# A change to a kernel

A Trainium2 kernel in raw Bass for eight cores. Each change is traced through the code before it is run; then its result is given, and at the end why.

## The inputs

From the reference program:

~~~python
D_MODEL = 1024
BATCH = 8
SEQ = 4096
DEPTH = 1
MEM_LEN = 256
MIX_WIDTH = D_MODEL
CONV_CH = MIX_WIDTH // 2
CONV_WIDTH = 31
CONV_PAD = CONV_WIDTH // 2
HEAD_DIM = 64
ATTN_CH = MIX_WIDTH - CONV_CH
N_Q_HEADS = ATTN_CH // HEAD_DIM
N_KV_HEADS = max(N_Q_HEADS // 4, 1)
KV_CH = N_KV_HEADS * HEAD_DIM
WINDOW = 128
BLOCK = 128
ROPE_THETA = 10000.0
MEM_HEADS = 4
MEM_HEAD_DIM = D_MODEL // MEM_HEADS
D_FF = -(-8 * D_MODEL // (3 * 256)) * 256
IN_COLS = 2 * CONV_CH + ATTN_CH + 2 * KV_CH
EPS = 1e-6
kernel_name = "hybrid_conformer_swa_encoder_block"
def setup_inputs(seed: int = 0) -> dict:
    key = jax.random.key(seed)
    ks = jax.random.split(key, 24)
    L = DEPTH
    def nrm(k, shape, scale):
        return jax.random.normal(k, shape, jnp.float32) * scale
    def gain(k, shape):
        return 1.0 + 0.05 * jax.random.normal(k, shape, jnp.float32)
    return {
        "x": nrm(ks[0], (BATCH, SEQ, D_MODEL), 1.0),
        "mem": nrm(ks[1], (BATCH, MEM_LEN, D_MODEL), 1.0),
        "g_mix": gain(ks[2], (L, D_MODEL)),
        "w_in": nrm(ks[3], (L, D_MODEL, IN_COLS), D_MODEL ** -0.5),
        "b_in": nrm(ks[4], (L, IN_COLS), 0.02),
        "w_dw": nrm(ks[5], (L, CONV_WIDTH, CONV_CH), CONV_WIDTH ** -0.5),
        "b_dw": nrm(ks[6], (L, CONV_CH), 0.02),
        "g_conv_ln": gain(ks[7], (L, CONV_CH)),
        "b_conv_ln": nrm(ks[8], (L, CONV_CH), 0.02),
        "attn_sink": nrm(ks[9], (L, N_Q_HEADS), 0.5),
        "w_out": nrm(ks[10], (L, MIX_WIDTH, D_MODEL), MIX_WIDTH ** -0.5),
        "b_out": nrm(ks[11], (L, D_MODEL), 0.02),
        "g_mem_q": gain(ks[12], (L, D_MODEL)),
        "g_mem_kv": gain(ks[13], (L, D_MODEL)),
        "w_mem_q": nrm(ks[14], (L, D_MODEL, D_MODEL), D_MODEL ** -0.5),
        "w_mem_kv": nrm(ks[15], (L, D_MODEL, 2 * D_MODEL), D_MODEL ** -0.5),
        "w_mem_o": nrm(ks[16], (L, D_MODEL, D_MODEL), D_MODEL ** -0.5),
        "g_ffn": gain(ks[17], (L, D_MODEL)),
        "w_gate": nrm(ks[18], (L, D_MODEL, D_FF), D_MODEL ** -0.5),
        "w_up": nrm(ks[19], (L, D_MODEL, D_FF), D_MODEL ** -0.5),
        "w_down": nrm(ks[20], (L, D_FF, D_MODEL), D_FF ** -0.5),
        "g_final": gain(ks[21], (D_MODEL,)),
    }
~~~

## The kernel

This version passes the check below. Parts that the changes do not touch are left out, as marked.

~~~python
import numpy as np
import concourse.bass as bass
import concourse.mybir as mybir
from concourse.bass_utils import run_bass_kernel_spmd
F32 = mybir.dt.float32
BF16 = mybir.dt.bfloat16
AF = mybir.ActivationFunctionType
ALU = mybir.AluOpType
P = 128
S = 4096
D = 1024
KC = 8
T = 512
NG = S // T
NB = S // P
# ... lines 16 to 19 left out
class Atom:
    __slots__ = ("w", "r")
    def __init__(self):
        self.w = ()
        self.r = []
class Buf:
    def __init__(self, atoms=None, excl=False):
        self.atoms = atoms if atoms is not None else [Atom()]
        self.excl = excl
def bufs(n):
    return [Buf() for _ in range(n)]
class DmaSem:
    def __init__(self, nc, name, group=False):
        self.sem = nc.alloc_semaphore(name)
        self.count = 0
        self.last = None
        self.group = group
class Op:
    __slots__ = ("e", "idx", "fn", "deps", "dma", "me", "waits", "signal", "cost", "nbytes", "n", "slack", "rank", "ready", "left", "succ", "start")
class Sched:
    ENG = ["pe", "act", "dve", "pool", "sp"]
    NEAR = {"pe": 0, "act": 1 << 30, "dve": 1 << 30, "pool": 1 << 30, "sp": 0}
    COST = {"pe": 1.0, "act": 0.6, "dve": 0.69, "pool": 0.6, "sp": 0.1}
    ISSUE = {"sp": 0.32, "act": 0.1, "pool": 0.6}
    LAT = {"pe": 0.3, "act": 0.12, "dve": 0.12, "pool": 0.15, "sp": 0.1}
    def __init__(self, nc):
        self.nc = nc
        self.eng = {"pe": nc.tensor, "act": nc.scalar, "dve": nc.vector, "pool": nc.gpsimd, "sp": nc.sync}
        self.ops = []
        self.bias = 0
        self.sems = {e: nc.alloc_semaphore("prog_" + e) for e in self.ENG}
    def op(self, e, fn, reads=(), writes=(), dma=None, cost=None, nbytes=0, after=(), touch=(), slack=0.0):
        xr = [b for b in reads if b.excl and b not in writes]
        if xr:
            writes = list(writes) + xr
            reads = [b for b in reads if not b.excl]
        deps = set(after)
        for b in reads:
            for a in b.atoms:
                deps.update(a.w)
        for b in writes:
            for a in b.atoms:
                deps.update(a.w)
                deps.update(a.r)
        o = Op()
        o.e = e
        o.fn = fn
        o.dma = dma
        o.cost = self.COST[e] if cost is None else cost
        o.nbytes = nbytes
        o.slack = slack
        o.rank = len(self.ops) + self.bias
        if dma is not None:
            o.cost = self.ISSUE[e]
            if dma.last is not None and not dma.group:
                deps.add(dma.last)
            dma.last = o
        o.deps = deps
        o.waits = []
        o.signal = False
        o.n = len(self.ops)
        self.ops.append(o)
        for b in list(reads) + list(touch):
            for a in b.atoms:
                a.r.append(o)
        for b in writes:
            for a in b.atoms:
                a.w = (o,)
                a.r = []
        return o
    def arrange(self):
        for o in self.ops:
# ... lines 92 to 94 left out
        for o in self.ops:
            for d in o.deps:
                d.succ.append(o)
        free = {e: 0.0 for e in self.ENG}
        queue = {"pool": 0.0, "hw": 0.0}
        wait = {e: [] for e in self.ENG}
        for o in self.ops:
            if o.left == 0:
                wait[o.e].append(o)
        for _ in range(len(self.ops)):
            t, e = min((max(free[e], min(o.ready for o in wait[e])), e) for e in self.ENG if wait[e])
            o = min((o for o in wait[e] if o.ready <= t), key=lambda z: z.rank)
# ... lines 107 to 111 left out
            else:
# ... lines 113 to 116 left out
                queue[q] = t0 + o.nbytes / rate
                end = queue[q] + 2.0
            for s in o.succ:
# ... lines 120 to 122 left out
                if s.left == 0:
                    s.ready += s.slack
                    wait[s.e].append(s)
        self.ops.sort(key=lambda z: (z.start, z.n))
    def finalize(self):
        self.arrange()
        count = {e: 0 for e in self.ENG}
        for o in self.ops:
# ... lines 131 to 138 left out
        targets = set()
        for o in self.ops:
# ... lines 141 to 145 left out
        for o in self.ops:
            if o.dma is None:
                opmap[(o.e, o.idx)] = o
        for o in self.ops:
            kn = known[o.e]
            need = {}
            for dep in sorted(o.deps, key=lambda z: z.n):
# ... lines 153 to 168 left out
            for k, v in need.items():
                o.waits.append((k, v))
                if kn.get(k, -1) < v:
                    kn[k] = v
                if isinstance(k, str):
                    opmap[(k, v)].signal = True
                    sn = snap.get((k, v))
                    if sn is not None:
                        for kk, vv in sn.items():
                            if kn.get(kk, -1) < vv:
                                kn[kk] = vv
# ... lines 180 to 186 left out
        for o in self.ops:
# ... lines 188 to 191 left out
        for o in self.ops:
            eng = self.eng[o.e]
            for k, v in o.waits:
                if isinstance(k, str):
                    eng.wait_ge(self.sems[k], rank[(k, v)])
                else:
                    eng.wait_ge(k.sem, v)
                nw += 1
            ins = o.fn()
            if o.dma is not None:
                ins.then_inc(o.dma.sem, 16)
            elif o.signal:
                ins.then_inc(self.sems[o.e], 1)
        self.stats = dict(n_ops=len(self.ops), n_waits=nw, signals=cnt, end=max(o.start for o in self.ops))
    def final_wait(self, e, dsems):
        eng = self.eng[e]
        for ds in dsems:
            if ds.count > 0:
                eng.wait_ge(ds.sem, ds.count)
NW = 42
WS = 98
NPAD = 15 + S + 35
ARENA_KB = 199
# ... lines 215 to 220 left out
def build_program():
    nc = bass.Bass("TRN2", target_bir_lowering=False)
    sc = Sched(nc)
    def dram_in(name, shape, dt=F32):
        return nc.dram_tensor(name, list(shape), dt, kind="ExternalInput").ap()
    def dram_tmp(name, shape, dt):
        return nc.dram_tensor(name, list(shape), dt, kind="Internal").ap()
    x_d = dram_in("x", [S, D])
    mem_d = dram_in("mem", [MEM, D])
    w_in_d = dram_in("w_in", [P, KC, 1792])
    b_in_d = dram_in("b_in", [1792])
    w_dw_d = dram_in("w_dw", [31, 512])
    b_dw_d = dram_in("b_dw", [512])
    vec_d = dram_in("vecs", [P, 40])
    sink_d = dram_in("attn_sink", [8])
    b_out_d = dram_in("b_out", [D])
    g_fin_d = dram_in("g_final", [D])
    w_out_d = dram_in("w_out", [P, KC * D])
    wmem_d = dram_in("w_memory", [8, P, 4096])
    gu_d = dram_in("w_gate_up", [11, P, 4096])
    wd_d = dram_in("w_down", [2, P, NFC * 512])
    rope_d = dram_in("rope", [NG, P, 4, 2, 64])
    ident_d = dram_in("c_ident", [P, P])
# ... lines 244 to 250 stand in the diff
    s_v = dram_tmp("s_v", [NPAD, 512], BF16)
# ... lines 252 to 258 stand in the diff
    ones_pad = sb("ones_pad", [P, P], BF16)
    bout_pad = sb("bout_pad", [P, D], BF16)
    mask = sb("mask", [P, 384], BF16)
    gfin = sb("gfin", [P, D], F32)
    vecs = sb("vecs_sb", [P, 40], F32)
    vech = sb("vech", [P, 8], F32)
    sink = sb("sink_sb", [P, 8], F32)
    nsink = sb("nsink", [P, 8], F32)
    mhalf = sb("mhalf", [P, 4], F32)
    NSTAT = 8
    stats = [sb("stat%d" % i, [P, 4], F32) for i in range(NSTAT)]
# ... lines 270 to 274 left out
    cb = Buf()
    cb2 = Buf()
    arena = sb("arena", [P, ARENA_KB * 512], BF16)
    atoms = [Atom() for _ in range(ARENA_KB * 2)]
# ... lines 279 to 286 left out
    def reg(off, nkb, dt, *shape):
        return view(off, nkb, dt, shape), Buf(atoms[int(off * 2):int((off + nkb) * 2)])
    def fresh(off, nkb):
        a = Atom()
        for b_ in atoms[int(off * 2):int((off + nkb) * 2)]:
            a.r.extend(b_.w)
            a.r.extend(b_.r)
        a.r = sorted(set(a.r), key=lambda z: z.n)
        return Buf([a])
    NBANK = 8
    banks = [nc.alloc_psum_tensor("bank%d" % i, [P, 512], F32) for i in range(NBANK)]
    bank_b = [Buf(excl=True) for _ in range(NBANK)]
    rot = {}
    flags = {}
    def take(key, lo, n):
        i = rot.get(key, 0)
        rot[key] = i + 1
        k = lo + i % n
# ... lines 305 to 314 left out
    def give_f(bk, bkb):
        free_f.append((bk, bkb))
    def give_p(g, bk, bkb):
        if g or ("late" in flags and not any(bkb is bank_b[i] for i in range(4))):
            free_p.append((bk, bkb))
        else:
            free_a.append((bk, bkb))
    def late_banks():
        flags["late"] = 1
        held = list(free_a)
        free_a.clear()
# ... lines 326 to 338 stand in the diff
        def f():
            ins = None
            n = len(pairs)
            for k, (l, r) in enumerate(pairs):
                ins = nc.tensor.matmul(out_ap, l, r, start=(k == 0), stop=(k == n - 1))
            return ins
        return f
    def tr_group(items):
        def f():
            ins = None
            for o, i_ in items:
# ... lines 350 to 355 left out
    def give_stat(st, stb):
        free_stat.append((st, stb))
# ... lines 358 to 368 left out
    csem = DmaSem(nc, "consts", True)
    csem2 = DmaSem(nc, "consts2", True)
    wst, wst_b = reg(167.5, 2, F32, 512)
    wh, wh_b = reg(165, 1, BF16, 512)
    band, band_b = reg(166, 0.5, BF16, 256)
    bpad, bpad_b = reg(159, 3.5, BF16, 1792)
    zt, zt_b = reg(166.5, 1, BF16, 512)
    w_in = [reg(67 + 3.5 * k, 3.5, BF16, 1792) for k in range(KC)]
    T8 = [reg(42 + 12.5 * k, 12.5, BF16, 64, WS) for k in range(2)]
    NX = 5
    xt = [reg(o_, 4, F32, D) for o_ in (95, 99, 103, 107, 111)]
    xt_sem = [DmaSem(nc, "xt%d" % k) for k in range(NX)]
    ropet = [reg(125 + 2 * k, 2, F32, 4, 2, 64) for k in range(2)]
    rope_sem = [DmaSem(nc, "rope%d" % k) for k in range(2)]
    ORDER = list(range(6)) + [NB, NB + 1] + list(range(6, NB))
    POS = {n: k for k, n in enumerate(ORDER)}
    def load_x(k):
        if k >= len(ORDER):
            return
        n = ORDER[k]
        ap, b_ = xt[k % NX]
        src = x_d[n * P:(n + 1) * P, :] if n < NB else mem_d[(n - NB) * P:(n - NB + 1) * P, :]
        dma("sp", ap, src, [], [b_], xt_sem[k % NX], [wop])
    def load_rope(g):
        ap, b_ = ropet[g % 2]
        dma("sp", ap, rope_d[g], [], [b_], rope_sem[g % 2])
    sc.op("dve", lambda: nc.vector.memset(wst, 0.0), writes=[wst_b])
    wsem = DmaSem(nc, "wdw")
    wop = dma("sp", wst[0:31, :], w_dw_d, [], [wst_b], wsem)
    bsem = DmaSem(nc, "band")
    dma("pool", band, band_d, [], [band_b], bsem)
    i1 = dma("pool", ident[:], ident_d, [], [], csem2)
# ... lines 401 to 410 stand in the diff
    sc.op("dve", lambda: nc.vector.memset(ones_pad[:], 0.0), writes=[cb2])
    sc.op("dve", lambda: nc.vector.memset(ones_pad[0:1, :], 1.0), writes=[cb2])
    sc.op("dve", lambda: nc.vector.memset(bout_pad[:], 0.0), writes=[cb2])
    sc.op("dve", lambda: nc.vector.memset(bpad, 0.0), writes=[bpad_b])
    sc.op("dve", lambda: nc.vector.memset(zt, 0.0), writes=[zt_b])
    i2 = dma("pool", mask[:], mask_d, [], [], csem2)
    bisem = DmaSem(nc, "bi")
    dma("pool", bpad[0:1, :], b_in_d.unsqueeze(0), [], [bpad_b], bisem)
    bosem = DmaSem(nc, "bo")
    dma("pool", bout_pad[0:1, :], b_out_d.unsqueeze(0), [], [cb2], bosem)
    id_b = Buf()
    id_b.atoms[0].w = (i1, i2)
    cb.atoms[0].w = (c1, c2)
    sc.op("dve", lambda: nc.vector.tensor_scalar(vech[:], vecs[:, 32:40], 0.5, None, ALU.mult), reads=[cb], writes=[cb2])
    sc.op("dve", lambda: nc.vector.tensor_scalar(nsink[:], sink[:], -1.0, None, ALU.mult), reads=[cb], writes=[cb2])
    v_tile = bufs(NB)
    v_pad = Buf()
    zsem = DmaSem(nc, "zpad", True)
    z1 = dma("sp", s_v[0:15, :], zt[0:15, :], [zt_b], [], zsem)
    z2 = dma("sp", s_v[15 + S:NPAD, :], zt[0:35, :], [zt_b], [], zsem)
    v_pad.atoms[0].w = (z1, z2)
    bdw = gfin
    gfin_b = Buf()
    bdsem = DmaSem(nc, "bdw")
    dma("sp", bdw[:, 0:512], b_dw_d.partition_broadcast(P), [], [gfin_b], bdsem)
    def build_t(e, get):
        ta, tb_ = T8[e % 2]
        done = []
        for k in range(13):
            n = min(8, WS - 8 * k)
# ... lines 441 to 447 left out
            sc.op("pe", f, reads=[band_b, wh_b], writes=[bkb], cost=0.05 + 0.04 * n)
            src = bk[:, 0:64 * n].rearrange("p (t c) -> p c t", c=64)
            dst = ta[:, :, 8 * k:8 * k + n]
            part = Buf()
            part.atoms[0].r = sorted(set(x_ for a in tb_.atoms for x_ in a.r), key=lambda z: z.n)
            if (k % 2 if e < 2 else k % 3 == 2):
                o = sc.op("dve", lambda src=src, dst=dst: nc.vector.tensor_copy(dst, src), reads=[bkb], writes=[part])
            else:
                o = sc.op("act", lambda src=src, dst=dst: nc.scalar.copy(dst, src), reads=[bkb], writes=[part])
            done.append(o)
# ... lines 458 to 465 stand in the diff
    rtA, rtA_b = reg(129, 2.5, F32, 640)
    rtB, rtB_b = reg(131.5, 2.5, F32, 640)
    qrot = [reg(134 + k, 1, BF16, 512) for k in range(2)]
    krot = [reg(136 + 0.5 * k, 0.5, BF16, P) for k in range(2)]
    tht = [reg(137 + 2 * k, 2, F32, 512) for k in range(2)]
    v2t = [reg(141 + k, 1, BF16, 512) for k in range(3)]
    v2_sem = [DmaSem(nc, "v2s%d" % k) for k in range(3)]
    qst = [reg(144 + 4 * k, 4, BF16, 4, T) for k in range(2)]
    kst = [reg(152 + 2 * k, 2, BF16, 2, T) for k in range(2)]
    vst = [reg(156 + 1.5 * k, 1.5, BF16, 4, 192) for k in range(2)]
    st_sem = [[DmaSem(nc, "st%d_%d" % (a_, k)) for k in range(2)] for a_ in range(3)]
    q_g = bufs(NG)
    k_g = bufs(NG)
    vv_g = bufs(NG)
    for k in range(2):
        sc.op("dve", lambda k=k: nc.vector.memset(kst[k][0], 0.0), writes=[kst[k][1]])
        sc.op("dve", lambda k=k: nc.vector.memset(vst[k][0], 0.0), writes=[vst[k][1]])
    casts = []
    scr_b = {}
# ... lines 485 to 492 stand in the diff
        cast(("gu", m), s_gu[m], gu_d[m])
    WDC = [(0, 8), (8, 16), (16, 22)]
    for u in range(2):
        for m, (c0, c1) in enumerate(WDC):
            cast(("wd", u, m), s_wd[u][:, c0 * 512:c1 * 512], wd_d[u][:, c0 * 512:c1 * 512])
    cast_n = [0]
    def next_cast(after):
        k = cast_n[0]
        if k >= len(casts):
# ... lines 502 to 508 stand in the diff
        if k >= len(ORDER):
            return
        st, stb = next_stat()
        xa, xb = xt[k % NX]
        na, nb_ = xnb[k % NXN]
        sq(xa, xb, na, nb_, st, stb)
        rstd(st, stb)
        scaled(na, nb_, xa, xb, st, stb)
        give_stat(st, stb)
    def a_trans(n, ha, hb, gc):
# ... lines 519 to 525 left out
    a_last = [None]
    def a_proj(n, c0, w):
        ha, hb = hT[n % 2]
        bk, bkb = bank_all()
        pairs = [(ones_pad[:], bpad[:, c0:c0 + w])] + [(ha[:, kc, :], w_in[kc][0][:, c0:c0 + w]) for kc in range(KC)]
        o = sc.op("pe", mm_group(bk[:, 0:w], pairs), reads=[cb2, bpad_b, hb] + [w_[1] for w_ in w_in], writes=[bkb], cost=pe_cost(9, w))
        a_last[0] = o
# ... lines 533 to 557 left out
    def a_qk(n):
# ... lines 559 to 567 left out
        sc.op("act", lambda: nc.scalar.copy(qst[g % 2][0][:, :, ts_], pq[:, 0:4, :]), reads=[bkb], writes=[qst[g % 2][1]])
        sc.op("act", lambda: nc.scalar.copy(kst[g % 2][0][0:64, 0, ts_], pq[0:64, 4, :]), reads=[bkb], writes=[kst[g % 2][1]], cost=0.27)
        sc.op("act", lambda: nc.scalar.copy(kst[g % 2][0][64:P, 1, ts_], pq[64:P, 4, :]), reads=[bkb], writes=[kst[g % 2][1]], cost=0.27)
        if t == 3:
            s_ = g % 2
            dma("sp", s_q[g], qst[s_][0].rearrange("p a n -> p (a n)"), [qst[s_][1]], [q_g[g]], st_sem[0][s_])
            dma("sp", s_k[:, :, g * T:(g + 1) * T], kst[s_][0], [kst[s_][1]], [k_g[g]], st_sem[1][s_])
            dma("sp", s_vv[:, 4 * g:4 * g + 4, :], vst[s_][0], [vst[s_][1]], [vv_g[g]], st_sem[2][s_])
    def a_glu(n):
        ba, bab = a_proj(n, 768, 512)
        bg, bgb = a_proj(n, 1280, 512)
        th, thb = tht[n % 2]
        vv, vvb = v2t[n % 3]
# ... lines 581 to 588 stand in the diff
    vws = [reg(7 * k, 7, BF16, 7, 512) for k in range(6)]
    vw_sem = [DmaSem(nc, "vw%d" % k) for k in range(6)]
    vw_last = [min(NB - 1, (WS * (7 * k + 6) + P - 16) // P) for k in range(6)]
    def load_vw(k):
        r0 = 7 * k * WS
# ... lines 594 to 600 stand in the diff
    mring_sem = [DmaSem(nc, "mring%d" % k) for k in range(5)]
    mslot = (0, 1, 2, 3, 4, 2, 3, 4)
    KmT = view(169, 4, BF16, (KC, MEM))
# ... lines 604 to 613 stand in the diff
        ua, ub = mring[mslot[k // 4]]
        w3 = fit(ua, (KC, 512))
        j = oc % 4
        bk, bkb = bank()
        sc.op("pe", mm_group(bk[:, 0:MEM], [(w3[:, kc, j * P:(j + 1) * P], memT[:, kc, :]) for kc in range(KC)]),
              reads=[ub] + memT_b, writes=[bkb], cost=pe_cost(8, MEM))
# ... lines 620 to 626 stand in the diff
        else:
            m = n - NB
            a_trans(n, memT[:, :, m * P:(m + 1) * P], memT_b[m], 16)
    for k in range(3):
        a_norm(k)
    trans(0)
    for k, n in enumerate(ORDER):
        if k + 1 < len(ORDER):
            trans(ORDER[k + 1])
        if n >= NB:
            a_norm(k + 3)
            load_x(k + NX)
# ... lines 639 to 641 left out
        bq, bqb = a_proj(n, 0, 512)
        bkv, bkvb = a_proj(n, 512, 256)
        a_rope(n, bq, bqb, bkv, bkvb)
        if n > 0:
            a_qk(n - 1)
        a_norm(k + 3)
        load_x(k + NX)
        a_glu(n)
        if 12 <= n < 28 and n % 2 == 0:
            mem_kv((n - 12) // 2, bank_all)
        for j in range(6):
# ... lines 653 to 668 stand in the diff
        ta, tb_ = T8[e % 2]
        for c0 in range(0, 64, 12):
            n = min(12, 64 - c0)
            bk, bkb = take("cv", 0, 2)
            def f(e=e, c0=c0, n=n, bk=bk, ta=ta):
                ins = None
                for k in range(n):
                    ins = nc.tensor.matmul(bk[0:WS, NW * k:NW * (k + 1)], ta[:, c0 + k, :], vw_ap[:, :, 64 * e + c0 + k],
                                           start=True, stop=True)
                return ins
            o = sc.op("pe", f, reads=[tb_] + [v_[1] for v_ in vws], writes=[bkb], cost=0.1 * n)
            src = bk[0:WS, 0:NW * n].rearrange("p (c b) -> p b c", c=n)
            cc = 64 * (e % 2) + c0
            dst = ya[0:WS, :, cc:cc + n]
            bb = bdw[0:WS, 64 * e + c0:64 * e + c0 + n].unsqueeze(1).to_broadcast([WS, NW, n])
# ... lines 684 to 695 stand in the diff
        return view(off, nkb, dt, shape), fresh(off, nkb)
    NSLOT = 4
    ring = [mk(8 * k, 8, BF16, 4096) for k in range(NSLOT)]
    ring_sem = [DmaSem(nc, "ring%d" % k) for k in range(NSLOT)]
    WK, _ = mk(137, 16, BF16, KC, D)
    WK_b = [fresh(137 + 2 * k, 2) for k in range(KC)]
    VW = view(153, 16, BF16, (KC, D))
    VW_b = [reg(153 + 2 * k, 2, BF16, D)[1] for k in range(KC)]
    def note(*key):
        flags[key] = flags.get(key, 0) + 1
    WO, WO_b = mk(40, 16, BF16, KC, D)
    wosem = DmaSem(nc, "wo")
    wo_op = dma("sp", WO.rearrange("p a n -> p (a n)"), s_out, [scr_b[("out", 0)], scr_b[("out", 1)]], [WO_b], wosem, [y0])
# ... lines 709 to 712 left out
    def ring_load(j, after=()):
        if j >= len(units):
            return
        key = units[j]
        assert scr_b[key].atoms[0].w
        ap, b_ = ring[j % NSLOT]
        if key[0] == "gu":
            src = s_gu[key[1]]
            n = 4096
        else:
            c0, c1 = WDC[key[2]]
            src = s_wd[key[1]][:, c0 * 512:c1 * 512]
            n = (c1 - c0) * 512
        dma("sp", ap[:, 0:n], src, [scr_b[key]], [b_], ring_sem[j % NSLOT], after)
# ... lines 727 to 734 left out
    def mem_steps():
        L = []
        def wk(u, dk):
            def f():
# ... lines 739 to 757 left out
                if dk == 7 and u == 0:
                    mload(7)
# ... lines 760 to 762 left out
        def vw_(u, hl, mt, uu):
            def f():
# ... lines 765 to 771 left out
                if uu:
                    sc.op("act", lambda: nc.scalar.copy(dst, bk[:]), reads=[bkb], writes=[VW_b[k]])
# ... lines 774 to 778 left out
        for u in range(2):
            for dk in range(8):
                L.append((28 + 4.5 * u + 0.55 * dk, wk(u, dk)))
        n = 0
        for u in range(2):
            for hl in range(2):
                for mt in range(2):
                    for uu in range(2):
                        L.append((37.5 + 0.6 * n, vw_(u, hl, mt, uu)))
                        n += 1
        return L
    for u in range(2, 5):
        mload(u)
# ... lines 792 to 798 left out
    m0_atoms = [actT_b[6 + c].atoms[0] for c in range(12)]
    xres = [[mk((105, 56)[s_] + 4 * t, 4, F32, D) for t in range(4)] for s_ in range(2)]
    xres_sem = [[DmaSem(nc, "xr%d_%d" % (s_, t)) for t in range(4)] for s_ in range(2)]
    out_sem = [[DmaSem(nc, "os%d_%d" % (s_, t)) for t in range(4)] for s_ in range(2)]
# ... lines 803 to 808 left out
    qT_sem = DmaSem(nc, "qT")
    Pt = view(181, 6, BF16, (8, 384))
    PTt = [view(187 + 2 * k, 2, BF16, (8, P)) for k in range(3)]
    p_atoms = [fresh(181 + 0.5 * k, 0.5).atoms[0] for k in range(24)]
    Pt_b = Buf(p_atoms[0:12])
    PTt_b = [Buf(p_atoms[12 + 4 * k:16 + 4 * k]) for k in range(3)]
    hTm0 = [(view(121 + 2 * k, 2, BF16, (KC, P)), Buf(m0_atoms[2 * k:2 * k + 2])) for k in range(2)]
    Pm0 = [(view(125 + 2 * k, 2, BF16, (4, MEM)), Buf(m0_atoms[4 + 2 * k:6 + 2 * k])) for k in range(2)]
    PmT0 = [(view(129 + 2 * k, 2, BF16, (KC, P)), Buf(m0_atoms[8 + 2 * k:10 + 2 * k])) for k in range(2)]
    hTm = [(view(181 + 2 * k, 2, BF16, (KC, P)), Buf(p_atoms[4 * k:4 * k + 4])) for k in range(2)]
    Pm = [(view(185 + 2 * k, 2, BF16, (4, MEM)), Buf(p_atoms[8 + 4 * k:12 + 4 * k])) for k in range(2)]
    PmT = [(view(189 + 2 * k, 2, BF16, (KC, P)), Buf(p_atoms[16 + 4 * k:20 + 4 * k])) for k in range(2)]
    kz, kz_b = mk(193, 3, BF16, 2, 768)
    kz_sem = DmaSem(nc, "kz")
    vz, vz_b = mk(196, 2.5, BF16, 6, 192)
# ... lines 824 to 830 stand in the diff
    asm_b = [bufs(5) for _ in range(NSM)]
    msm = [sb("msm%d" % k, [P, 12], F32) for k in range(2)]
    msm_b = [bufs(3) for _ in range(2)]
    free_xn = list(xn2)
    free_asm = [(asm[k], asm_b[k]) for k in range(NSM)]
    def prefetch(g):
        lo = 4 * g - 1
        b0 = max(lo, 0)
        b1 = min(lo + 6, NB)
        def f():
            dma("sp", qT.rearrange("p a n -> p (a n)"), s_q[g], [q_g[g]], [qT_b], qT_sem, (), 0.0 if g else 30.0)
            gs = sorted(set(b_ // 4 for b_ in range(b0, b1)))
            dma("sp", kz[:, :, (b0 - lo) * P:(b1 - lo) * P], s_k[:, :, b0 * P:b1 * P], [k_g[k] for k in gs], [kz_b], kz_sem, (), 0.0 if g else 30.0)
            dma("sp", vz[:, b0 - lo:b1 - lo, :], s_vv[:, b0:b1, :], [vv_g[k] for k in gs], [vz_b], vz_sem, (), 0.0 if g else 30.0)
            for t in range(2 if g else 4):
                y_load(g, t)
            note("pre", g)
        return f
    yl_last = [None]
    def pace(g):
        if g == 0:
            next_cast([sc.ops[-1]])
# ... lines 853 to 860 stand in the diff
        return lambda: flags.get(key, 0) >= 1
    def xn_free():
        return len(free_xn) >= 1
    def p_chains(g, last_f=None, off=0.0, bias=0):
        chains = []
        bias_now = [bias]
        xs = xres[g % 2]
        cur = [None]
        def start():
            cur[0] = []
            chains.append(cur[0])
        def add(tau, fn, *guards):
# ... lines 873 to 877 left out
            cur[0].append((tau + off, ranked, guards))
        def xload(t):
            def f():
                b = 4 * g + t
                dma("sp", xs[t][0], x_d[b * P:(b + 1) * P, :], [], [xs[t][1]], xres_sem[g % 2][t], yl0 if g < 2 else (), 0.0)
                note("x", g, t)
            return f
        def ln_stat(t):
            def f():
                ya, yb = ybuf(g, t)
# ... lines 888 to 894 stand in the diff
            return f
        def ln_z(t):
            def f():
                ya, yb = ybuf(g, t)
                bs, bb = bnst[t % 2], bnst_b[t % 2]
                za, zb = zt4[t]
                sc.op("dve", lambda: nc.vector.tensor_scalar(za, ya, bs[:, 6:7], bs[:, 9:10], ALU.subtract, ALU.mult),
                      reads=[yb, bb], writes=[zb], cost=0.55)
                if t + 2 < 4 and g > 0:
                    y_load(g, t + 2)
# ... lines 905 to 917 left out
        def ln_silu(cc):
            def f():
                pst, bkb = lnb[cc // 2]
                src = pst[:, cc % 2, :]
                (ta, tb), (wa, wb) = sil[cc % 2]
                sc.op("act", lambda: nc.scalar.activation(ta, src, AF.Tanh, bias=vech[:, 4 + cc:5 + cc], scale=vech[:, cc:cc + 1]),
                      reads=[bkb, cb2], writes=[tb], cost=0.78)
                sc.op("dve", lambda: nc.vector.tensor_scalar(wa, src, vech[:, cc:cc + 1], vech[:, 4 + cc:5 + cc], ALU.mult, ALU.add),
                      reads=[bkb, cb2], writes=[wb], cost=0.81)
                sc.op("dve", lambda: nc.vector.scalar_tensor_tensor(ymixT[:, cc, :], ta, 1.0, wa, ALU.add, ALU.mult),
                      reads=[tb, wb], writes=[ymc_b[cc]])
# ... lines 929 to 933 left out
        def attention(t, t0):
# ... lines 935 to 941 left out
            def scores(pp):
                def f():
                    bl = []
                    for h2 in range(2):
# ... lines 946 to 955 left out
                        bl.append((bk, bkb))
                    st[("bk", pp)] = bl
                return f
            def smax(pp):
                def f():
                    a = st["s"]
                    b_ = st["b"]
                    for h2 in range(2):
                        bk, bkb = st[("bk", pp)][h2]
                        sc.op("dve", lambda bk=bk, h2=h2: nc.vector.tensor_reduce(
                            a[:, 0, 2 * pp + h2:2 * pp + h2 + 1], bk[:, w0:w1], mybir.AxisListType.X, ALU.max),
                            reads=[bkb], writes=[b_[0]], cost=0.56)
                    c = slice(2 * pp, 2 * pp + 2)
                    sc.op("dve", lambda: nc.vector.scalar_tensor_tensor(a[:, 1, c], a[:, 0, c], -0.125, nsink[:, c], ALU.mult, ALU.min),
                          reads=[b_[0], cb2], writes=[b_[1]], cost=0.17)
                return f
            def exps(pp):
                def f():
                    a = st["s"]
                    b_ = st["b"]
                    flags["Pt"] = 1
                    for h2 in range(2):
                        hh = 2 * pp + h2
                        bk, bkb = st[("bk", pp)][h2]
                        sc.op("act", lambda bk=bk, hh=hh: nc.scalar.activation(
                            Pt[:, hh, w0:w1], bk[:, w0:w1], AF.Exp, bias=a[:, 1, hh:hh + 1], scale=0.125, accum_out=a[:, 2, hh:hh + 1]),
                            reads=[bkb, b_[1]], writes=[Pt_b, b_[2]], cost=0.78)
                        give_p(g, bk, bkb)
                return f
            def den1():
                a = st["s"]
                b_ = st["b"]
                sc.op("dve", lambda: nc.vector.tensor_tensor(a[:, 3, :], a[:, 1, :], sink[:], ALU.add),
                      reads=[b_[1], cb], writes=[b_[3]], cost=0.17)
                sc.op("act", lambda: nc.scalar.activation(a[:, 3, :], a[:, 3, :], AF.Exp), reads=[b_[3]], writes=[b_[3]], cost=0.2)
            def den2():
                a = st["s"]
                b_ = st["b"]
                sc.op("dve", lambda: nc.vector.tensor_tensor(a[:, 4, :], a[:, 3, :], a[:, 2, :], ALU.add),
                      reads=[b_[2], b_[3]], writes=[b_[4]], cost=0.17)
                sc.op("dve", lambda: nc.vector.reciprocal(a[:, 4, :], a[:, 4, :]), reads=[b_[4]], writes=[b_[4]], cost=0.21)
                for hh in range(8):
                    sc.op("dve", lambda hh=hh: nc.vector.tensor_scalar(Pt[:, hh, w0:w1], Pt[:, hh, w0:w1], a[:, 4, hh:hh + 1], None, ALU.mult),
                          reads=[b_[4]], writes=[Pt_b], cost=0.33)
                free_asm.append((a, b_))
            def ptr(k):
                def f():
# ... lines 1003 to 1006 left out
                    sc.op("act", lambda: nc.scalar.copy(PTt[k], pst), reads=[bkb], writes=[PTt_b[k]], cost=1.02)
# ... lines 1008 to 1012 left out
            def pv():
                bk, bkb = bank_p(g)
                pairs = []
                for k in kbs:
                    for h2 in range(2):
                        pairs.append((vz[:, t + k, 64 * h2:64 * h2 + P], PTt[k][:, 4 * h2:4 * h2 + 4, :]))
# ... lines 1019 to 1035 left out
            for pp in range(4):
                sp_ = 1.6 if g else 1.9
                seq.append((t0 + sp_ * pp, scores(pp), (banks_free(g, 2),)))
                seq.append((t0 + sp_ * pp + 1.0, smax(pp), ()))
                seq.append((t0 + sp_ * pp + 1.8, exps(pp), (pt_free,) if pp == 0 else ()))
            for tau, fn, gd in sorted(seq, key=lambda z: z[0]):
# ... lines 1042 to 1048 left out
        def proj(t, weights, wbufs, lhs, lhsb, bias):
            out = []
            for u in range(2):
                bk, bkb = bank_p(g)
                pairs = [(lhs(k), weights[:, k, u * 512:(u + 1) * 512]) for k in range(KC)]
                rd = list(lhsb) + list(wbufs)
                if bias:
                    pairs = [(ones_pad[:], bout_pad[:, u * 512:(u + 1) * 512])] + pairs
                    rd = rd + [cb2]
                sc.op("pe", mm_group(bk[:], pairs), reads=rd, writes=[bkb], cost=pe_cost(len(pairs), 512))
                out.append((bk, bkb))
# ... lines 1060 to 1067 left out
        def out_proj(t, t0):
            st = {}
            def a():
                pace(g)
# ... lines 1072 to 1076 left out
        def norm_chain(t, t0, use, *guards):
# ... lines 1078 to 1087 left out
            def n4():
# ... lines 1089 to 1093 left out
                free_xn.append(st["x"])
# ... lines 1095 to 1102 left out
            add(t0 + 3.4, n4, banks_free(g, 1), *guards[1:2])
            add(t0 + 4.0, n5, *guards[1:2])
        def mem_chain(t, t0):
            st = {}
            ha, hb = (hTm if g else hTm0)[t % 2]
            pa, pb = (Pm if g else Pm0)[t % 2]
            pta, ptb = (PmT if g else PmT0)[t % 2]
            ms = msm[t % 2]
            msb = msm_b[t % 2]
            def ev_m(p):
                pst, bkb = p
# ... lines 1114 to 1120 stand in the diff
                    bk, bkb = st["s"][u]
                    sc.op("dve", lambda u=u, bk=bk: nc.vector.tensor_reduce(
                        ms[:, 2 * u:2 * u + 2], bk[:].rearrange("p (h m) -> p h m", h=2), mybir.AxisListType.X, ALU.max),
                        reads=[bkb], writes=[msb[0]])
                sc.op("dve", lambda: nc.vector.tensor_scalar(ms[:, 0:4], ms[:, 0:4], -1.0 / 16, None, ALU.mult), reads=[msb[0]], writes=[msb[0]], cost=0.17)
            def s_exp():
                for h in range(4):
                    bk, bkb = st["s"][h // 2]
                    sc.op("act", lambda h=h, bk=bk: nc.scalar.activation(
                        pa[:, h, :], bk[:, (h % 2) * MEM:(h % 2 + 1) * MEM], AF.Exp, bias=ms[:, h:h + 1], scale=1.0 / 16, accum_out=ms[:, 4 + h:5 + h]),
                        reads=[bkb, msb[0]], writes=[pb, msb[1]], cost=0.67)
# ... lines 1132 to 1138 left out
            def p_tr():
# ... lines 1140 to 1143 left out
                sc.op("act", lambda: nc.scalar.copy(pta, pst), reads=[bkb], writes=[ptb], cost=1.02)
# ... lines 1145 to 1169 left out
        cur[0].sort(key=lambda z: z[0])
# ... lines 1171 to 1187 left out
    def final_steps(g):
        L = []
        xs = xres[g % 2]
        for t in range(4):
# ... lines 1192 to 1197 left out
            def f3(t=t, st=st):
                s_, sb2 = st["s"]
                sc.op("dve", lambda: nc.vector.scalar_tensor_tensor(xs[t][0], xs[t][0], s_[:, 2:3], gfin[:], ALU.mult, ALU.mult),
                      reads=[sb2, gfin_b], writes=[xs[t][1]], cost=1.3)
# ... lines 1202 to 1206 left out
            L.append((0.3 + 1.2 * t, f1))
            L.append((1.2 + 1.2 * t, f2))
            L.append((2.4 + 1.2 * t, f3))
            L.append((5.0 + 1.2 * t, f4))
        return L
    def f_steps(g):
        L = []
        xs = xres[g % 2]
        def unit(c):
# ... lines 1216 to 1250 left out
            L.append((3.5 * c, gate))
            L.append((3.5 * c + 1.75, up))
            L.append((3.5 * c + 1.8, th))
            L.append((3.5 * c + 2.9, w))
            L.append((3.5 * c + 3.7, a))
        for c in range(NFC):
            unit(c)
        for u in range(2):
            st = {}
            def chunk(u, c, st):
                def f():
                    if c == 0:
                        st["b"] = [bank_f() for _ in range(4)]
                    m = [k for k, (c0, c1) in enumerate(WDC) if c0 <= c < c1][0]
                    c0, c1 = WDC[m]
                    ua, ub = ring_use()
                    w3 = fit(ua[:, 0:(c1 - c0) * 512], (c1 - c0, 512))
                    for t in range(4):
                        bk, bkb = st["b"][t]
                        sc.op("pe", lambda t=t, bk=bk: nc.tensor.matmul(bk[:], actT[c][:, t * P:(t + 1) * P], w3[:, c - c0, :],
                                                                      start=(c == 0), stop=(c == NFC - 1)),
                              reads=[actT_b[c], ub], writes=[bkb], cost=0.223)
                    if c == c1 - 1:
# ... lines 1274 to 1282 left out
            for c in range(NFC):
                L.append((77.6 + 19.8 * u + 0.87 * c, chunk(u, c, st)))
            for t in range(4):
                L.append((77.6 + 19.2 + 19.8 * u + 0.1 + 0.1 * t, ev(u, st, t)))
        return L
    def run(fixed, chains):
        fixed = sorted(fixed, key=lambda z: z[0])
        heads = [[0, 0.0, fixed and [(z[0], z[1], z[2:]) for z in fixed]]] + [[0, 0.0, c] for c in chains]
        heads = [h for h in heads if h[2]]
        while heads:
            h = min(heads, key=lambda z: z[2][z[0]][0] + z[1])
# ... lines 1294 to 1305 left out
    yl0 = [yl_last[0]]
    def pre(g, tau=98.0):
        return [(tau, prefetch(g), (lambda: flags.get(("att", g - 1), 0) >= 4, seen("ln", g - 1)))]
    for j in range(NSLOT):
        ring_load(j, [wo_op, yl_last[0]])
# ... lines 1311 to 1315 left out
    for g in range(1, NG):
# ... lines 1317 to 1322 left out
        if g + 2 < NG:
            ch.append(pre(g + 2))
# ... lines 1325 to 1345 left out
def _layout(f):
# ... lines 1347 to 1349 left out
    w_in = f("w_in").reshape(D, 1792)[:, cols].reshape(KC, P, 1792).transpose(1, 0, 2)
# ... lines 1351 to 1357 left out
    for w in (wkv[:, :D], wkv[:, D:]):
        for u in range(2):
            units.append(w[:, 512 * u:512 * u + 512].reshape(KC, P, 512).transpose(1, 0, 2).reshape(P, 4096))
    for u in range(2):
        units.append(wq[:, 512 * u:512 * u + 512].T.reshape(4, P, D).transpose(1, 0, 2).reshape(P, 4096))
    for u in range(2):
        units.append(wo[512 * u:512 * u + 512].reshape(4, P, D).transpose(1, 0, 2).reshape(P, 4096))
# ... lines 1365 to 1370 left out
    d = dict(w_in=w_in, b_in=f("b_in").reshape(1792)[cols], w_dw=f("w_dw").reshape(31, 512), b_dw=f("b_dw").reshape(512),
# ... lines 1372 to 1375 left out
def kernel(**inputs):
    if "prog" not in _CACHE:
        _CACHE["prog"] = build_program()
    nc, sc = _CACHE["prog"]
# ... lines 1380 to 1383 left out
    mem = f("mem")
    in_maps = []
    for c in range(8):
        m = dict(shared)
        m["x"] = np.ascontiguousarray(x[c])
        m["mem"] = np.ascontiguousarray(mem[c])
        in_maps.append(m)
    res = run_bass_kernel_spmd(nc, in_maps, core_ids=list(range(8)))
    out = np.stack([np.asarray(res.results[c]["out"], dtype=np.float32) for c in range(8)], axis=0)
    return out
~~~

## The check

Each version is built for the chip and then run in the instruction-level simulator with its race detector on. The run must end, and the outputs must be finite and agree with the reference within bounds. A version can fail by a data race, a semaphore race, a deadlock, NaN or inf, wrong values, a read of memory that it has not written, or a refusal by the build. The simulator fills memory that was never written with NaN and refuses most reads of bytes that still belong to an earlier tile. The race detector takes semaphore waits and drains, with what follows from them, as order. Queue order serves between TensorE's matmuls and transposes, except in the row-tile case below; on another engine it does not order a compute instruction's write after an earlier compute instruction's read, whatever the distance. It also counts as data races, when nothing orders them, two engines on one PSUM bank and 32-partition quadrant, reads included; two matmuls from different row tiles of one tiling mode into one bank and quadrant; and two Pool instructions in which different Q7 cores both read or both write the same 16 partitions, the cores being counted from each operand's start partition. A wait on an engine's compute instruction covers its earlier compute instructions. Most reads of SBUF or PSUM bytes last written under another tensor's name are refused, padding included.

## Change 1, to the kernel above

~~~diff
--- before.py
+++ after.py
@@ -244,7 +244,6 @@
     mask_d = dram_in("c_mask", [P, 384])
     band_d = dram_in("c_band", [P, 256])
     out_d = nc.dram_tensor("out", [S, D], F32, kind="ExternalOutput").ap()
-    s_mem = dram_tmp("s_mem", [8, P, 4096], BF16)
     s_out = dram_tmp("s_out", [P, KC * D], BF16)
     s_gu = dram_tmp("s_gu", [11, P, 4096], BF16)
     s_wd = dram_tmp("s_wd", [2, P, NFC * 512], BF16)
@@ -252,7 +251,7 @@
     s_q = dram_tmp("s_q", [NG, P, 4 * T], BF16)
     s_k = dram_tmp("s_k", [P, 2, S], BF16)
     s_vv = dram_tmp("s_vv", [P, NB, 192], BF16)
-    s_y = dram_tmp("s_y", [NW * WS, 512], F32)
+    s_y = dram_tmp("s_y", [4, WS, NW, P], F32)
     def sb(name, shape, dt):
         return nc.alloc_sbuf_tensor(name, list(shape), dt)
     ident = sb("ident", [P, P], BF16)
@@ -326,13 +325,13 @@
         for bk, bkb in held:
             give_p(0, bk, bkb)
         free_a.extend((banks[i], bank_b[i]) for i in range(4))
-    def dma(e, out, in_, reads, writes, sem, after=(), slack=0.0):
+    def dma(e, out, in_, reads, writes, sem, after=(), slack=0.0, k=1.0):
         eng = {"sp": nc.sync, "act": nc.scalar, "pool": nc.gpsimd}[e]
         n = 1
         for s_ in in_.shape:
             n *= s_
         n *= 2 if in_.dtype == BF16 else 4
-        return sc.op(e, lambda: eng.dma_start(out=out, in_=in_), reads=reads, writes=writes, dma=sem, nbytes=n, after=after, slack=slack)
+        return sc.op(e, lambda: eng.dma_start(out=out, in_=in_), reads=reads, writes=writes, dma=sem, nbytes=n * k, after=after, slack=slack)
     def pe_cost(k, n):
         return 0.05 + k * (0.006 + n * 0.000435)
     def mm_group(out_ap, pairs):
@@ -401,10 +400,31 @@
     c1 = dma("sp", vecs[:], vec_d, [], [], csem)
     c2 = dma("sp", sink[:], sink_d.partition_broadcast(P), [], [], csem)
     win_sem = [DmaSem(nc, "win%d" % k) for k in range(KC)]
-    for k in range(KC):
-        dma("pool", w_in[k][0], w_in_d[:, k, :], [], [w_in[k][1]], win_sem[k])
+    wstage = [reg(7 * k if k < 6 else 170 + 7 * (k - 6), 7, F32, 1792) for k in range(KC)]
+    def load_win(k):
+        dma("sp", wstage[k][0], w_in_d[:, k, :], [], [wstage[k][1]], win_sem[k], [wop])
+    def conv_win(k):
+        sa, sb2 = wstage[k]
+        wa, wb = w_in[k]
+        for c0, c1, e in ((0, 640, "dve"), (640, 1216, "act"), (1216, 1792, "pool")):
+            part = Buf([Atom()])
+            part.atoms[0].r = list(wb.atoms[0].r)
+            if e == "dve":
+                o = sc.op("dve", lambda c0=c0, c1=c1: nc.vector.tensor_copy(wa[:, c0:c1], sa[:, c0:c1]), reads=[sb2], writes=[part], cost=0.55)
+            elif e == "act":
+                o = sc.op("act", lambda c0=c0, c1=c1: nc.scalar.copy(wa[:, c0:c1], sa[:, c0:c1]), reads=[sb2], writes=[part], cost=0.7)
+            else:
+                o = sc.op("pool", lambda c0=c0, c1=c1: nc.gpsimd.tensor_copy(wa[:, c0:c1], sa[:, c0:c1]), reads=[sb2], writes=[part], cost=1.3)
+            for a in wb.atoms:
+                a.w = a.w + (o,)
     load_rope(0)
-    for n in range(NX):
+    load_x(0)
+    for k in range(4):
+        load_win(k)
+    load_x(1)
+    for k in range(4, KC):
+        load_win(k)
+    for n in range(2, NX):
         load_x(n)
     sc.op("dve", lambda: nc.vector.tensor_scalar(wh, wst, 0.5, None, ALU.mult), reads=[wst_b], writes=[wh_b])
     sc.op("dve", lambda: nc.vector.memset(mhalf[:], -0.5), writes=[cb2])
@@ -458,8 +478,14 @@
         for a in tb_.atoms:
             a.w = tuple(done)
             a.r = []
+    for k in range(4):
+        conv_win(k)
     build_t(0, bank_all)
+    for k in range(4, 6):
+        conv_win(k)
     build_t(1, bank_all)
+    for k in range(6, KC):
+        conv_win(k)
     NXN = 3
     xnb = [reg(o_, 2, BF16, D) for o_ in (115, 117, 119)]
     hT = [reg(121 + 2 * k, 2, BF16, KC, P) for k in range(2)]
@@ -485,8 +511,6 @@
     def cast(key, dst, src):
         casts.append((key, dst, src))
         scr_b[key] = Buf()
-    for u in range(8):
-        cast(("mem", u), s_mem[u], wmem_d[u])
     for u in range(2):
         cast(("out", u), s_out[:, u * 4096:(u + 1) * 4096], w_out_d[:, u * 4096:(u + 1) * 4096])
     for m in range(11):
@@ -502,7 +526,7 @@
             return
         cast_n[0] += 1
         key, dst, src = casts[k]
-        rd = [scr_b[casts[k - 3][0]]] if 3 <= k < 16 else []
+        rd = [scr_b[casts[k - 3][0]]] if 3 <= k < 13 else []
         dma("pool", dst, src, rd, [scr_b[key]], DmaSem(nc, "cast%d" % k), after)
     xstat = {}
     def a_norm(k):
@@ -581,8 +605,8 @@
         sc.op("act", lambda: nc.scalar.activation(th, bg[:], AF.Tanh, scale=0.5), reads=[bgb], writes=[thb])
         sc.op("dve", lambda: nc.vector.scalar_tensor_tensor(vv, th, 1.0, ba[:], ALU.add, ALU.mult),
               reads=[thb, bab], writes=[vvb])
-        dma("sp", s_v[15 + n * P:15 + (n + 1) * P, :], vv, [vvb], [v_tile[n]], v2_sem[n % 3])
-    CAST_AT = (0, 2, 4, 6, 8, 10, 13, 15, 18, 20, 23, 25, 28)
+        dma("sp", s_v[15 + n * P:15 + (n + 1) * P, :], vv, [vvb], [v_tile[n]], v2_sem[n % 3], (), 0.0, 1.5)
+    CAST_AT = (1, 4, 7, 9, 11, 13, 15, 17, 19, 21, 23, 25, 27, 29, 31)
     def trans(n):
         a_trans(n, hT[n % 2][0], hT[n % 2][1], 0)
     vw_ap, _ = reg(0, 42, BF16, NW, 512)
@@ -594,7 +618,7 @@
         s0 = s_v[r0:r0 + 1, 0:512]
         full = bass.AP(s0.tensor, s0.offset, [[512, P], [WS * 512, 7], [1, 512]])
         lo = max(0, r0 - 15) // P
-        dma("sp", vws[k][0], full, [v_tile[n] for n in range(lo, vw_last[k] + 1)] + [v_pad], [vws[k][1]], vw_sem[k], (), 14.0 if k < 5 else 3.0)
+        dma("sp", vws[k][0], full, [v_tile[n] for n in range(lo, vw_last[k] + 1)] + [v_pad], [vws[k][1]], vw_sem[k], (), 14.0 if k < 5 else 3.0, 1.5)
     memT, memT_b = reg(173, 4, BF16, KC, MEM)
     memT_b = [memT_b, memT_b]
     mring = [reg(o_, 8, BF16, 4096) for o_ in (181, 189, 113, 121, 129)]
@@ -604,10 +628,10 @@
     KmT_b = [reg(169 + 0.5 * k, 0.5, BF16, MEM)[1] for k in range(KC)]
     VmT = view(109, 4, BF16, (KC, MEM))
     VmT_b = [reg(109 + 0.5 * k, 0.5, BF16, MEM)[1] for k in range(KC)]
-    def mload(u):
+    def mload(u, after=()):
         k = mslot[u]
         ap, b_ = mring[k]
-        dma("sp", ap, s_mem[u], [scr_b[("mem", u)]], [b_], mring_sem[k], (), 8.0)
+        dma("pool", ap, wmem_d[u], [], [b_], mring_sem[k], after)
     def mem_kv(k, bank):
         dst, dstb = ((KmT, KmT_b), (VmT, VmT_b))[k // 8]
         oc = k % 8
@@ -620,7 +644,7 @@
         sc.op("act", lambda: nc.scalar.copy(dst[:, oc, :], bk[:, 0:MEM]), reads=[bkb], writes=[dstb[oc]], cost=0.4)
         if k in (11, 15):
             mload(k // 4 + 3)
-    CAST_AT = (0, 2, 4, 6, 8, 10, 13, 15, 18, 20, 23, 25, 28)
+    CAST_AT = (1, 4, 7, 9, 11, 13, 15, 17, 19, 21, 23, 25, 27, 29, 31)
     def trans(n):
         if n < NB:
             a_trans(n, hT[n % 2][0], hT[n % 2][1], 0)
@@ -653,16 +677,17 @@
             if vw_last[j] == n:
                 load_vw(j)
         if n in CAST_AT:
-            next_cast([a_last[0]])
-            if cast_n[0] in (1, 2):
-                mload(cast_n[0] - 1)
+            k = CAST_AT.index(n)
+            if k < 2:
+                mload(k, [a_last[0]])
+            else:
+                next_cast([a_last[0]])
     a_qk(NB - 1)
     yq = [reg(67 + 21 * k, 21, F32, NW, P) for k in range(2)]
     yq_sem = [DmaSem(nc, "yq%d" % k) for k in range(2)]
     y_b0 = bufs(4)
     y_b1 = bufs(4)
     yq_sem2 = [DmaSem(nc, "yr%d" % k) for k in range(2)]
-    y_view = s_y.rearrange("(b p) c -> p b c", p=WS)
     for e in range(8):
         q = e // 2
         ya, yb = yq[q % 2]
@@ -684,12 +709,10 @@
             sc.op("dve", lambda src=src, dst=dst, bb=bb: nc.vector.tensor_tensor(dst, src, bb, ALU.add),
                   reads=[bkb, gfin_b], writes=[yb], cost=0.1 + 0.05 * n)
         if e % 2:
-            y0 = dma("sp", y_view[:, 0:6, q * P:(q + 1) * P], ya[0:WS, 0:6], [yb], [y_b0[q]], yq_sem[q % 2])
-            y1 = dma("sp", y_view[:, 6:NW, q * P:(q + 1) * P], ya[0:WS, 6:NW], [yb], [y_b1[q]], yq_sem2[q % 2], [y0], 8.0 if q == 3 else 0.0)
+            y0 = dma("sp", s_y[q][:, 0:6, :], ya[0:WS, 0:6], [yb], [y_b0[q]], yq_sem[q % 2])
+            y1 = dma("sp", s_y[q][:, 6:NW, :], ya[0:WS, 6:NW], [yb], [y_b1[q]], yq_sem2[q % 2], [y0], 8.0 if q == 3 else 0.0)
         if e + 2 < 8:
             build_t(e + 2, lambda: take("tb", 2, 2))
-        if e in (2, 4, 6):
-            next_cast([o])
     gfsem = DmaSem(nc, "gfin")
     dma("sp", gfin[:], g_fin_d.partition_broadcast(P), [], [gfin_b], gfsem)
     def mk(off, nkb, dt, *shape):
@@ -824,7 +847,7 @@
     vz_sem = DmaSem(nc, "vz")
     zt4 = [mk(36 + t, 1, BF16, 512) for t in range(4)]
     yt = [mk(32 + 2 * k, 2, F32, 512) for k in range(2)]
-    yt_sem = [DmaSem(nc, "yt%d" % k) for k in range(4)]
+    yt_sem = [DmaSem(nc, "yt%d" % k, True) for k in range(4)]
     sil = [(yt[0], yt[1]), (mk(84, 2, F32, 512), mk(86, 2, F32, 512))]
     thf = [mk(80 + 2 * k, 2, F32, 512) for k in range(2)]
     xn2 = [mk(88 + 2 * k, 2, BF16, D) for k in range(2)]
@@ -853,8 +876,24 @@
     def ybuf(g, t):
         return sil[1][t - 2] if g == 0 and t > 1 else yt[t % 2]
     def y_load(g, t):
-        b = 4 * g + t
-        yl_last[0] = dma("sp", ybuf(g, t)[0], s_y[b * P:(b + 1) * P, :], y_b0 + (y_b1 if g else []), [ybuf(g, t)[1]], yt_sem[t % 2 + (2 if g == 0 and t > 1 else 0)])
+        ya, yb = ybuf(g, t)
+        y4 = ya.rearrange("p (q c) -> p q c", q=4)
+        sem = yt_sem[t % 2 + (2 if g == 0 and t > 1 else 0)]
+        lo = (4 * g + t) * P
+        hi = lo + P
+        ops = []
+        prior = sorted(set(x_ for a in yb.atoms for x_ in list(a.w) + a.r), key=lambda z: z.n)
+        r = lo
+        while r < hi:
+            w_, p0 = r // WS, r % WS
+            n = min(WS - p0, hi - r)
+            ops.append(dma("sp", y4[r - lo:r - lo + n], s_y[:, p0:p0 + n, w_, :].rearrange("q p c -> p q c"),
+                           y_b0 + (y_b1 if g else []), [], sem, prior, 0.0, 2.0))
+            r += n
+        for a in yb.atoms:
+            a.w = tuple(ops)
+            a.r = []
+        yl_last[0] = ops[-1]
     def banks_free(g, n):
         return lambda: len(free_p if g else free_a) >= n
     def seen(*key):
@@ -888,7 +927,6 @@
                 bs, bb = bnst[t % 2], bnst_b[t % 2]
                 sc.op("dve", lambda: nc.vector.bn_stats(bs[:, 0:6], ya), reads=[yb], writes=[bb], cost=0.69)
                 sc.op("dve", lambda: nc.vector.bn_aggr(bs[:, 6:8], bs[:, 0:6]), reads=[bb], writes=[bb], cost=0.19)
-                pace(g)
                 sc.op("dve", lambda: nc.vector.tensor_scalar(bs[:, 8:9], bs[:, 7:8], EPS, None, ALU.add), reads=[bb], writes=[bb], cost=0.16)
                 sc.op("pool", lambda: nc.gpsimd.tensor_tensor(bs[:, 9:10], bs[:, 8:9], mhalf[:, 0:1], ALU.pow),
                       reads=[bb, cb2], writes=[bb])
@@ -1114,7 +1152,8 @@
                 sc.op("act", lambda: nc.scalar.copy(ha, pst), reads=[bkb], writes=[hb], cost=1.02)
             norm_chain(t, t0 - 4, ev_m, lambda: (g == 0 or flags.get(("att", g), 0) >= 4) and (t < 2 or flags.get(("mc", g, t - 2), 0) >= 1))
             def s_mm():
-                pace(g)
+                if t < 2:
+                    pace(g)
                 st["s"] = proj(t, WK, WK_b, lambda k: ha[:, k, :], [hb], False)
             def s_max():
                 for u in range(2):
~~~

### Trace

1. Diff in order.
 - `s_mem` is dropped.
 - `s_y` goes from `[NW*WS, 512]` to `[4, WS, NW, P]`.
 - `dma` gains `k`, a cost factor only.
 - `w_in` is loaded by SP as F32 into `wstage[0..7]` and converted by DVE, ACT and Pool. `load_x` is interleaved.
 - The eight "mem" casts go, and the `rd` bound becomes 13.
 - `CAST_AT` has 15 entries; the first two call `mload`.
 - `mload` becomes a Pool casting DMA from `wmem_d`.
 - The y stores use the new layout, and three `next_cast` calls after conv are removed.
 - `yt_sem` becomes group, and `y_load` splits into several DMAs.
 - `pace` leaves `ln_stat`, and `s_mm` keeps it for t<2.

2. Staging space. `wstage[k]` for k<6 covers 0 to 42 KB, and k=6, 7 cover 170–177 and 177–184. One stage is 1792*4 = 7168 bytes = 7 KB. Live early neighbours are T8 at 42–67, `w_in` at 67–95, wh 165, band 166, zt 166.5 and wst 167.5–169.5. None overlaps. Later users include `vws` at 0–42, KmT 169–173, memT 173–177 and mring[0] 181–189. These take their Bufs from the shared `atoms`, and the conversions are registered there by `reads=[sb2]`. The next writers therefore wait for them.

3. Are the three converters tracked for readers? Each has a private `part`, then `a.w = a.w + (o,)` for every atom of `wb`. The first trip gives (dve), then (dve, act), then (dve, act, pool). `a_proj` reads `w_[1]` for all eight and so depends on all 24 ops. The columns 0–640, 640–1216 and 1216–1792 are disjoint and cover the row. `part.atoms[0].r` copies only the first atom's readers, but nothing printed used 67–95 earlier. The Pool copy is SBUF to SBUF from partition 0, so each Q7 core keeps its own 16 partitions. Legal and ordered.

4. `load_win` needs `wop`, which is assigned above the call. Each `win_sem[k]` carries one DMA. Source `[128,1792]` F32 matches its F32 target, so HWDGE makes no cast.

5. `mload` now casts F32 to BF16 from the Pool queue. The Trainium skill's DMA page allows a cast only on SWDGE, which this is. Slots 0 and 1 (181, 189) load at n=1 and n=4; `mem_kv(0)` runs at n=12 and reads `mring[mslot[0]]`. Slot 0 overlaps `wstage[7]` at 181–184, and its shared atoms make the load wait for k=7's conversions. Slots 2–4 are repeated by units 5–7; reuse is held by atom readers and by `dma.last`. The reads in `wk` and `vw_` are partly left out, but any consumer of the slot depends on the load whatever queue issued it.

6. `k = CAST_AT.index(n)` overwrites the loop's `k`. In the printed lines nothing after it in that trip uses `k`, and `enumerate` rebinds it. Harmless.

7. Are all weights still cast? The list is 2 + 11 + 6 = 19. Phase A makes 15 − 2 = 13 calls, covering out 0–1 and gu 0–10. In group 0, `out_proj` calls `pace` four times and `s_mm` twice, making 6. 13 + 6 = 19, with no spare. `wo_op` needs out 0 and 1, cast at n=7 and 9. The first four ring loads need gu entries, cast in phase A. The wd entries finish inside group 0's chains, before gate/up use can bring the ring to them. The run loop is partly left out, but `assert scr_b[key].atoms[0].w` guards a data order that puts feed-forward use after the mem chain. The count is tight and sufficient.

8. y store. `s_y[q][:, 0:6, :]` is [98,6,128] against `ya[0:WS, 0:6]` [98,6,128]; the second part is [98,36,128]. Token r lies at window r//98, row r%98, as before.

9. y load by hand.
 - g=0, t=0: rows 0–97 from w=0, then 98–127 from w=1 (30 rows).
 - g=0, t=3: r=384 gives w=3, p0=90, n=8; r=392 gives w=4, n=98; r=490 gives w=5, n=22. The sum is 128. The greatest window is 5, within `0:6`, so `y_b0` alone suffices.
 - Last block: lo=3968 gives w=40, p0=48, n=50; then r=4018 gives w=41, p0=0, n=78. The sum is 128, with w < 42.
 - Source after rearrange is [n,4,128], destination `y4` rows [n,4,128]. Partitions stay in dim 0 on the SBUF side.

10. Ordering of the pieces. Each has `writes=[]` and `after=prior`, where `prior` holds all writers and readers of the buffer. Then `a.w = tuple(ops)`, so `bn_stats` depends on every piece. WAR against `sil[0]` users, which share yt[0] and yt[1], lies in `prior`.

11. Does group mode race on the semaphore? `group` removes the chain on `dma.last`. For yt_sem[0] the first generation has two DMAs, 16 + 16 = 32. Consumers depend on both, so the needed value is 32 and only both completions reach it. The next generation waits for those consumers through `prior`, so its increments cannot fill an earlier wait. Could pieces be numbered out of order? They share deps, engine and slack and have rising rank, so `arrange` keeps them in order.

12. `yl_last[0] = ops[-1]` is used alone by ring and x loads. It is the third piece on yt_sem[3], value 48, and that semaphore is used only once (g==0, t=3). The wait at 48 is exact.

13. How a group wait value is chosen is left out. If it were the semaphore's final total, the reused yt_sem[0] and [1] would never reach it at the first read, a hang. The printed const groups list all members in their atoms, `(c1, c2)`, `(i1, i2)`, `(z1, z2)`, which a per-op value needs. No printed line shows a total. This stays the main uncertainty.

14. Removed waits. The `next_cast` calls after conv only paced Pool DMAs. Each cast's readers still depend on `scr_b[key]`. Step 7 accounts for every key.

15. Weighing. No printed line yields a race, a wrong index or a missing writer. The riskiest access is the split y load on a reused group semaphore; `a.w = tuple(ops)` with `prior` closes it if wait values are per DMA. The forecast is a pass, with a hang as the alternative.

Verdict before the run: it passes the check (chance of passing: 77 in 100).

### Result

The version passed the check.

## Why change 1 passed

A near version failed with a data race:

~~~text
RaceCondition: Single-core race (core 0)
WRITE(arena) without proper synchronization with prior op WRITE(arena) that updates yt0 to 48, but this WRITE only waited on yt0 >= 32. Both are SDMA packets (numbered per (queue, engine) ring, over the whole run, in the order their producers registered them): prior is packets on HWDGE queue of SP (qSPDynamicHW) engines 0,1,2,3,4,5,6,7,8,9,10,11,12 (#151 on engine 0); current is packets on HWDGE queue of SP (qSPDynamicHW) engines 0,1,2,3,4,5,6,7,8,9,10,11,12,13 (#153 on engine 0): the two DMAs spray these bytes over their engines differently (or the simulator does not know which engine moves w [cut]
[cut]
~~~

From that version to this one:

~~~diff
--- before.py
+++ after.py
@@ -883,4 +883,5 @@
         hi = lo + P
         ops = []
+        prior = sorted(set(x_ for a in yb.atoms for x_ in list(a.w) + a.r), key=lambda z: z.n)
         r = lo
         while r < hi:
@@ -888,8 +889,9 @@
             n = min(WS - p0, hi - r)
             ops.append(dma("sp", y4[r - lo:r - lo + n], s_y[:, p0:p0 + n, w_, :].rearrange("q p c -> p q c"),
-                           y_b0 + (y_b1 if g else []), [yb] if not ops else [], sem, (), 0.0, 2.0))
+                           y_b0 + (y_b1 if g else []), [], sem, prior, 0.0, 2.0))
             r += n
         for a in yb.atoms:
             a.w = tuple(ops)
+            a.r = []
         yl_last[0] = ops[-1]
     def banks_free(g, n):
~~~

The riskiest place is `y_load`, where one buffer is now filled by two or three DMAs on a `group` semaphore. `group` drops the chain on `dma.last`, so only `deps` order the pieces. Each takes `prior`, every writer and reader of the buffer's atoms gathered before the loop. `a.w = tuple(ops)` then makes each consumer depend on all pieces, and `a.r = []` clears the readers already waited for.

The near version gave `[yb]` only to the first piece. Later pieces depended on the s_y stores alone, so they could be issued while an earlier filling was unfinished or unread. Its message shows this: a write to the arena waited for `yt0 >= 32` while an earlier write took yt0 to 48.

The pair is likely this. Block 4 (g=1, t=0) splits into 76 and 52 rows, and 52 rows spray over 13 engines, as in the message. Block 6 splits into 16, 98 and 14 rows; 98 or 14 rows give 14 engines, and both overlap rows 76 to 127.

The deciding rule is on the DMA skill page and agrees with the message: two DMA writes to the same bytes are not ordered by sharing a queue; a wait for the earlier one's full completion count orders them. The chip was not run.

The trace in hindsight. The forecast was right. Step 10 decided it, with step 11: `prior` on every piece, `a.w = tuple(ops)` for the consumers. Step 14 says the removed calls "only paced Pool DMAs"; false: `next_cast([o])` also issued a cast each time, three in all. Step 7 covers them: 2 + 11 + 6 = 19 casts, 13 + 4 + 2 = 19 calls. The row splits 98 + 30, 8 + 98 + 22 and 50 + 78 recount correctly, as does 48 on yt_sem[3]. Steps 5 and 7 rest partly on left-out consumers and the run loop, step 11 on left-out parts of `arrange`. Step 13's doubt is settled: the message shows waits at intermediate counts, and this version ran to its end.

To carry over. When one tile load is split into several DMAs on a semaphore without a chain, check that every piece, not just the first, waits for the tile's earlier writers and readers, and that consumers depend on all pieces.
